# A change to a kernel

A Trainium2 kernel in Tile. Each change is traced through the code before it is run; then its result is given, and at the end why.

## The inputs

From the reference program:

~~~python
D_MODEL = 1024
BATCH = 1
SEQ = 256
DEPTH = 1
N_META = 16
ATTN_HEADS = 4
ATTN_HEAD_DIM = 64
ATTN_VALUE_DIM = 2 * ATTN_HEAD_DIM
ATTN_WIDTH = ATTN_HEADS * ATTN_VALUE_DIM
CONV_WIDTH = D_MODEL - ATTN_WIDTH
CONV_K = 3
MIX_WIDTH = ATTN_WIDTH + CONV_WIDTH
IN_PROJ_WIDTH = 3 * ATTN_WIDTH + 3 * CONV_WIDTH
N_EXPERTS = 16
EC_CAPACITY_FACTOR = 2
D_FF_EXPERT = 2 * D_MODEL
ROPE_THETA = 10000.0
Q_BLOCK = 128
NORM_EPS = 1e-6
N_BRANCHES = 4
BRANCH_WIDTH = 512
D_FF = 4 * D_MODEL
DN_HEADS = 4
DN_HEAD_DIM = 128
DN_CONV = 4
DN_CHUNK = 64
MLA_HEADS = 4
MLA_Q_RANK = 256
MLA_KV_RANK = 128
MLA_NOPE = 128
MLA_ROPE = 64
MLA_V = 128
MLA_QK_DIM = MLA_NOPE + MLA_ROPE
SG_GROUPS = 4
SG_GROUP_DIM = 128
SG_CHUNK = 128
FOX_HEADS = 4
FOX_HEAD_DIM = 128
D_IN = sum(IN_SPLITS)
_drawn_inputs = setup_inputs
def setup_inputs(seed=0):
    out = dict(first_inputs(seed))
    for name, value in second_inputs(seed + 1).items():
        if name != "x":
            out[name + "_2"] = value
    return out
def setup_inputs(seed=0):
    import zlib
    import numpy as np
    out = dict(_drawn_inputs(seed))
    spreads = {}
    factors = {'lambda_q1': 8.0,
     'attn_subln_g': 3.729,
     'ffn_norm_g': 3.964,
     'mla_q_norm_g_2': 6.351,
     'mla_kv_norm_g_2': 3.432,
     'mla_qk_q_g_2': 6.075,
     'mla_qk_k_g_2': 6.016,
     'fox_q_norm_g_2': 4.181,
     'fox_k_norm_g_2': 4.613,
     'dn_out_norm_g_2': 3.466,
     'sg_v_norm_g_2': 4.938,
     'sg_b_s_2': 3.411}
    for name, (base, spread) in spreads.items():
        noise = np.random.default_rng([zlib.crc32(name.encode()), seed]).standard_normal(out[name].shape)
        drawn = base * np.exp(spread * noise) if base else spread * noise
        out[name] = __import__('jax').numpy.asarray(drawn.astype(out[name].dtype))
    for name, factor in factors.items():
        out[name] = (out[name] * factor).astype(out[name].dtype)
    return out
~~~

## The kernel

This version passes the check below. Parts that the changes do not touch are left out, as marked.

~~~python
from contextlib import ExitStack, nullcontext
import numpy as np
import concourse.bass as bass
import concourse.tile as tile
from concourse import mybir
F32 = mybir.dt.float32
F32R = mybir.dt.float32r
BF = mybir.dt.bfloat16
I32 = mybir.dt.int32
AF = mybir.ActivationFunctionType
ALU = mybir.AluOpType
AX = mybir.AxisListType
PSUM = bass.MemoryType.PSUM
EPS = 1e-6
NE = 16
CAP = 34
L1 = 272
TT = ((128, 16), (128, 144), (16, 0))
MR = 48
CONST = {}
def _consts():
    f = np.float32
    out, at = [], 0
    def put(name, a):
        nonlocal at
        a = np.asarray(a, f)
        full = np.zeros((128, a.shape[1]), f)
        full[: a.shape[0]] = a
        CONST[name] = (at, a.shape[1], a.shape[0])
        out.append(full)
        at += a.shape[1]
    i = np.arange(128)
    put("ident", np.eye(128))
    rot = np.zeros((128, 128))
    for b in range(0, 128, 64):
        for j in range(32):
            rot[b + 32 + j, b + j] = -1.0
            rot[b + j, b + 32 + j] = 1.0
    put("rot", rot)
# ... lines 40 to 44 left out
    put("tri", (i[:, None] <= i[None, :]))
    put("ones", np.ones((128, 128)))
    put("iota", np.broadcast_to(np.arange(1, CAP + 1, dtype=f), (128, CAP)))
    return np.concatenate(out, axis=1)
CONSTS1 = _consts()
class Ctx:
    holds = []
def persistent(g, ctx):
    tc, nc = g.tc, g.nc
    g.slots, g.nchunk = [], -1
    g.ws, g.nsplit = [], -1
    g.cst = ctx.enter_context(tc.tile_pool(name="cst", bufs=1))
    g.ident = g.cst.tile([128, 128], F32, name="ident")
# ... lines 58 to 64 left out
def load_ident(g):
    at, n, _ = CONST["ident"]
    g.nc.scalar.dma_start(g.ident, g.I["consts"][:, at : at + n])
def load_const(g, pool, name, tag=None, eng=None):
    at, n, rows = CONST[name]
    t = pool.tile([rows, n], F32, tag=tag or "c_" + name, name="c_" + name)
    (eng or g.nc.sync).dma_start(t, g.I["consts"][:rows, at : at + n])
    return t
class Split:
    def __init__(self, tiles, per, cols):
        self.tiles, self.per, self.cols = tiles, per, cols
    def __getitem__(self, ix):
        p, k = ix[0], ix[1]
        if self.cols:
            lo = ix[2].start
            i = lo // self.per
            return self.tiles[i][p, k, lo - i * self.per : ix[2].stop - i * self.per]
        return self.tiles[k // self.per][(p, k % self.per) + tuple(ix[2:])]
def load(g, src, a, b, loads=1):
    nc = g.nc
    g.nchunk += 1
    pool = g.slots[g.nchunk % len(g.slots)]
    r = pool.tile([128, 2048], F32, tag="raw", name="raw")
    rv = r[:, : a * b].rearrange("p (a b) -> p a b", a=a)
    for i in range(loads):
# ... lines 90 to 98 stand in the diff
    else:
# ... lines 100 to 123 stand in the diff
    r = pool.tile([128, n], F32, tag=tag, name="rs_r")
    ins = nc.vector.tensor_scalar(t[:rows], ss[:rows], 1.0 / width, EPS, op0=ALU.mult, op1=ALU.add)
    nc.gpsimd.tensor_tensor(r[:rows], t[:rows], g.nhalf[:rows, :n], op=ALU.pow)
    return (r, ins) if first else r
def keep_warm(g, n, ins, p):
    z = g.ident.bitcast(BF)
    with g.tc.issue_after(ins.ins):
        for _ in range(n):
            g.nc.tensor.matmul(p[:, :256], z[:, 0:128], z, start=True, stop=True)
def block1(g):
    tc, nc, I = g.tc, g.nc, g.I
    lam_init = 0.8 - 0.6
    tw = dict(reuse_waits="tile")
    p1 = g.cl.enter_context(tc.tile_pool(name="p1", bufs=1))
    cM = ExitStack()
    w = cM.enter_context(tc.tile_pool(name="w_1", bufs=2, side="right"))
    g.ws, g.nsplit = [w], -1
    px = cM.enter_context(tc.tile_pool(name="px", bufs=1, side="right"))
    x2 = p1.tile([MR, 1024], F32, name="x2")
    xin = [g.h[:, 0], g.h[:, 1], x2]
    vec = p1.tile([128, 21], F32, name="vec")
    cw, fg = vec[:, 0:12].rearrange("p (j k) -> p j k", j=3), vec[:, 12:20]
    convh = px.tile([128, 4, L1], F32R, name="convh")
    convl = px.tile([128, 4, L1], F32R, name="convl")
    hT = px.tile([128, 8, L1], F32, name="hT")
    qT = px.tile([128, 4, L1], F32, tag="qT", name="qT")
    kT = px.tile([128, 4, L1], F32, tag="kT", name="kT")
    with ExitStack() as cA:
        sm = cA.enter_context(tc.tile_pool(name="sm1", bufs=4))
        pA = cA.enter_context(tc.tile_pool(name="pA", bufs=1))
        wA = cA.enter_context(tc.tile_pool(name="wA", bufs=2))
        w3 = cA.enter_context(tc.tile_pool(name="w3", bufs=2))
        ps = cA.enter_context(tc.tile_pool(name="psA", bufs=2, space=PSUM))
        pt = cA.enter_context(tc.tile_pool(name="psT", bufs=2, space=PSUM))
        pz = cA.enter_context(tc.tile_pool(name="psZ", bufs=1, space=PSUM))
        pa = cA.enter_context(tc.tile_pool(name="psO", bufs=2, space=PSUM))
# ... lines 160 to 173 stand in the diff
        xh = pA.tile([128, 8, L1], F32R, name="xh")
        xl = pA.tile([128, 8, L1], F32R, name="xl")
        mg = p1.tile([128, 8], F32, name="mg")
        vr = pA.tile([21, 128], F32, name="vr")
        vv = pA.tile([128, 3, 4, 128], F32, name="vv")
        ucv = pA.tile([128, 4, L1 + 2], F32, name="ucv")
        osb = [pA.tile([128, 4, 128], F32, name=f"osb{i}") for i in range(2)]
        osm = pA.tile([128, 128], F32, name="osm")
        R = pA.tile([128, L1], F32, name="R")
        R2 = pA.tile([128, L1], F32, name="R2")
        ones = pA.tile([128, 128], F32, name="ones1")
        zero = wA.tile([128, 128], F32, tag="aT", name="zero")
        nc.vector.memset(zero, 0.0)
        nc.gpsimd.memset(ones, 1.0)
# ... lines 188 to 233 stand in the diff
                    nc.vector.tensor_scalar(
                        dg[i][:rows, :rows], g.ident[:rows, :rows], r[:rows, i : i + 1], None, op0=ALU.mult
                    )
            with tc.issue_after(mm.ins):
                for i, (rows, col) in enumerate(TT):
                    nc.tensor.matmul(p[:, col : col + rows], ones[:rows], dg[i][:rows, :rows], start=True, stop=True)
            nc.vector.tensor_copy(R, p[:, :L1])
            for t in (cos, sin):
                nc.gpsimd.tensor_tensor(t, t, R, op=ALU.mult)
            nc.gpsimd.tensor_tensor(R2, R, R, op=ALU.mult)
            return r
        def rope(dst, p, scale):
            s = w3.tile([128, L1], F32, tag="rs_s", name="rope_s")
            nc.scalar.activation(s, p[:, :L1], AF.Copy, scale=scale)
            rp = pt.tile([128, 512], F32, tag="pt", name="rope_r")
            nc.tensor.matmul(rp[:, :L1], rot, s, start=True, stop=True)
# ... lines 250 to 253 left out
        def softmax_T(s, rows):
# ... lines 255 to 258 left out
            for j in range(2):
                nc.scalar.activation(
                    e[:rows, j], s[:rows, j, :L1], AF.Exp, bias=nm[:rows, j : j + 1], accum_out=sums[:rows, j : j + 1]
# ... lines 262 to 270 left out
            p = pa.tile([128, 512], F32, tag="pt", name="aT_p")
            for kt, (kr, kc) in enumerate(TT):
                nc.tensor.transpose(p[:kr, kt * 128 : kt * 128 + rows], a1[:rows, kc : kc + kr], g.ident[:rows, :rows])
# ... lines 274 to 278 left out
        def attend(h):
            for i, (rows, col) in enumerate(TT[:2]):
                s = pz.tile([128, 2, 512], F32, tag="pz", name="scores")
                for j in range(2):
                    nc.tensor.matmul(
                        s[:rows, j, :L1],
                        qT[64 * j : 64 * j + 64, h, col : col + rows],
                        kT[64 * j : 64 * j + 64, h, :],
# ... lines 287 to 290 left out
                o = pa.tile([128, 512], F32, tag="pt", name="o_p")
                for kt, (kr, kc) in enumerate(TT):
# ... lines 293 to 295 left out
                nc.scalar.activation(osb[i][:, h], o[:rows, :128], AF.Copy)
        def attend_meta():
            s = pz.tile([128, 2, 512], F32, tag="pz", name="scores")
            nc.vector.memset(s[:, :, :L1], 0.0)
            for h in range(4):
                for j in range(2):
                    nc.tensor.matmul(
                        s[32 * h : 32 * h + 16, j, :L1],
                        qT[64 * j : 64 * j + 64, h, 0:16],
                        kT[64 * j : 64 * j + 64, h, :],
# ... lines 306 to 309 left out
            o = pa.tile([128, 512], F32, tag="pt", name="o_p")
            nc.vector.memset(o[:, :128], 0.0)
            for kt, (kr, kc) in enumerate(TT):
# ... lines 313 to 317 left out
            nc.scalar.activation(osm, o[:, :128], AF.Copy)
        def subln(src, n, col, rows):
            sq = wA.tile([128, 4, 128], F32, tag="e", name="osq")[:, :n]
            nc.gpsimd.tensor_tensor(sq, src, src, op=ALU.mult)
            ss = sm.tile([128, 4], F32, tag="oss", name="oss")
            nc.vector.tensor_reduce(ss[:, :n], sq, axis=AX.X, op=ALU.add)
            r = rstd(g, sm, ss[:, :n], 128, n, 128, tag=f"ors{n}")
            nc.vector.tensor_tensor(
                sq, src, r.rearrange("p (h o) -> p h o", o=1).to_broadcast([128, n, 128]), op=ALU.mult
            )
            p = pt.tile([128, 512], F32, tag="pt", name="mixT_p")
            for h in range(n):
                nc.tensor.transpose(p[:, h * 128 : h * 128 + 128], sq[:, h], g.ident)
            pv = p[:, : n * 128].rearrange("p (h t) -> p h t", h=4)[:, :, :rows]
            mh = atth[:, :, col : col + rows]
            nc.scalar.activation(mh, pv, AF.Copy, scale=sub8)
            nc.vector.scalar_tensor_tensor(
                attl[:, :, col : col + rows], pv, sub8, mh.bitcast(F32), op0=ALU.mult, op1=ALU.subtract
            )
        def vblock(b, p):
            s = w3.tile([128, L1], F32, tag="rs_s", name="v_s")
            nc.scalar.activation(s, p[:, :L1], AF.Copy)
            q = pt.tile([128, 512], F32, tag="pt", name="v_p")
            for i, (rows, col) in enumerate(TT):
                nc.tensor.transpose(q[:rows, i * 128 : i * 128 + 128], s[:, col : col + rows], g.ident)
            nc.vector.tensor_tensor(
                vv[:, 0:2, b],
                q[:, 0:256].rearrange("p (a b) -> p a b", a=2),
                r[:, 0:2].rearrange("p (h o) -> p h o", o=1).to_broadcast([128, 2, 128]),
                op=ALU.mult,
# ... lines 348 to 360 stand in the diff
            nc.vector.tensor_copy(vec, p[:, 0:21])
            nc.vector.tensor_scalar(sub8, vec[:, 20:21], 1.0 - lam_init, None, op0=ALU.mult)
            lp = wA.tile([128, 2, 64], F32, tag="e", name="lp")
            nc.vector.tensor_tensor(lp, lamv[:, 0::2], lamv[:, 1::2], op=ALU.mult)
            ls = pA.tile([128, 2], F32, name="ls")
            nc.vector.tensor_reduce(ls, lp, axis=AX.X, op=ALU.add)
            le = pA.tile([128, 2], F32, name="le")
            nc.scalar.activation(le, ls, AF.Exp)
            nc.vector.tensor_tensor(nlam, le[:, 1:2], le[:, 0:1], op=ALU.subtract)
            nc.vector.tensor_scalar(nlam, nlam, -lam_init, None, op0=ALU.add)
        lamv = pA.tile([128, 4, 64], F32, name="lamv")
        kinds = {"q": 0, "k": 512, "v": 1024, "x": 1536, "b": 2048, "c": 2560}
# ... lines 373 to 402 stand in the diff
                    rope(kT[:, b], p, 1.0)
                elif kd == "v":
                    vblock(b, p)
# ... lines 406 to 411 stand in the diff
                    u = ucv[:, b, 1 : L1 + 1]
                    nc.vector.tensor_tensor(u, p[:, :L1], u, op=ALU.mult)
                    nc.gpsimd.tensor_tensor(u, u, R2, op=ALU.mult)
                else:
                    t = w3.tile([128, L1], F32, tag="rs_s", name="cv")
                    nc.scalar.activation(t, ucv[:, b, 0:L1], AF.Copy, scale=cw[:, 0, b : b + 1])
                    for tap in (1, 2):
                        nc.vector.scalar_tensor_tensor(
                            t, ucv[:, b, tap : tap + L1], cw[:, tap, b : b + 1], t, op0=ALU.mult, op1=ALU.add
                        )
                    nc.gpsimd.tensor_tensor(t, t, R, op=ALU.mult)
# ... lines 423 to 433 stand in the diff
    g.Sg = rx.tile([128, 2, 8, 64], F32, name="Sg")
    nc.gpsimd.memset(g.xg, 0.0)
    nc.gpsimd.memset(g.Sg, 0.0)
    g.S = rx.tile([128, 2, 8, CAP], F32R, name="S")
    g.Sm = rx.tile([MR, 8, CAP], F32R, name="Sm")
    g.pos = rx.tile([128, 3, NE], F32, tag="pos", name="pos")
    g.aff = aff = rx.tile([128, 3, NE], F32, tag="aff", name="aff")
    with ExitStack() as c1:
        pB = c1.enter_context(tc.tile_pool(name="pB", bufs=1, **tw))
        po = c1.enter_context(tc.tile_pool(name="psO", bufs=2, space=PSUM, **tw))
        pt = c1.enter_context(tc.tile_pool(name="psR", bufs=4, space=PSUM, **tw))
# ... lines 445 to 447 left out
        nc.vector.tensor_tensor(gw, gw, fg.rearrange("p (k o) -> p k o", o=1).to_broadcast([128, 8, NE]), op=ALU.mult)
        tri = pB.tile([128, 128], BF, name="tri")
        trim = pB.tile([16, MR], BF, name="trim")
        one = pB.tile([128, 128], BF, name="one")
        nc.vector.tensor_copy(tri, trif)
        nc.vector.memset(trim, 0.0)
        nc.vector.tensor_copy(trim[:, 0:16], trif[:16, :16])
        nc.vector.tensor_copy(trim[:, 32:48], trif[:16, :16])
        nc.vector.memset(one, 1.0)
        four = pB.tile([128, NE], F32, name="four")
        nc.vector.tensor_tensor(four, g.ident[:, 0:NE], g.ident[:, 32 : 32 + NE], op=ALU.add)
        for a in (64, 96):
            nc.vector.tensor_tensor(four, four, g.ident[:, a : a + NE], op=ALU.add)
# ... lines 461 to 466 left out
        sqj = pB.tile([128, 256], BF, name="sqj")
        def logits(ds):
            ins = None
            for d in ds[::-1]:
                c = 32 * (d % 4)
                with tc.issue_after(ins.ins) if ins else nullcontext():
                    i = nc.tensor.matmul(lgT[c : c + NE, :L1], gw[:, d], hT[:, d], start=(d < 4), stop=(d > 3))
                ins = ins or i
        for c in range(4):
            cs = slice(c * 256, c * 256 + 256)
            wh, wl = chunk(g, I["w_out"][0][:, cs].rearrange("(k p) f -> p k f", p=128), 8, 256, cols=True)
            for j in range(2):
                d = 2 * c + j
                js = slice(j * 128, j * 128 + 128)
                o = po.tile([128, 512], F32, tag="po", name="wo_p")
                for n, k in enumerate((4, 5, 6, 7, 0, 1, 2, 3)):
                    mh, ml = (atth, attl) if k < 4 else (convh, convl)
                    nc.tensor.matmul(o[:, :L1], wh[:, k, js], mh[:, k % 4], start=(n == 0), stop=False)
                    nc.tensor.matmul(o[:, :L1], wh[:, k, js], ml[:, k % 4], start=False, stop=False)
                    nc.tensor.matmul(o[:, :L1], wl[:, k, js], mh[:, k % 4], start=False, stop=(n == 7))
                nc.vector.tensor_tensor(hT[:, d], o[:, :L1], hT[:, d], op=ALU.add)
            if c:
                logits(((0, 1, 2, 3), (4, 5), (6, 7))[c - 1])
            p = pt.tile([128, 512], F32, tag="pt", name="h_p")
            pm = pt.tile([128, 512], F32, tag="pt", name="hm_p")
            for j in range(2):
                d = 2 * c + j
                hm3 = pB.tile([128, MR], F32, tag="hm3", bufs=2, name="hm3")
                nc.gpsimd.tensor_copy(hm3.rearrange("p (o t) -> p o t", o=3), mb(hT[:, d, 0:16], 3))
                for i, (rows, col) in enumerate(TT[:2]):
                    u = p[:, i * 256 + j * 128 : i * 256 + j * 128 + 128]
                    nc.tensor.transpose(u, hT[:, d, col : col + rows], g.ident)
                nc.tensor.transpose(pm[:MR, j * 128 : j * 128 + 128], hm3, g.ident)
# ... lines 500 to 502 left out
            for i in range(3):
                rows, src = (MR, pm[:MR, :256]) if i == 2 else (128, p[:, i * 256 : i * 256 + 256])
                last = nc.scalar.activation(sqj[:rows], src, AF.Square, accum_out=ss[:rows, i, c : c + 1])
            if c < 3:
                nc.vector.tensor_copy(g.h[:, :, cs], p.rearrange("p (t f) -> p t f", t=2))
                nc.vector.tensor_copy(x2[:, cs], pm[:MR, :256])
        for i, (rows, col) in enumerate(TT):
            ins = nc.tensor.matmul(tok[:rows, i], lgs[:, col : col + rows], four, start=True, stop=True)
        warm(g.W[0], ins)
        cM.close()
        if g.dbg and "h1" in g.dbg:
            nc.sync.dma_start(g.dbg["h1"][0:16], x2[0:16])
# ... lines 515 to 526 left out
        r, ins = rstd(g, pB, ss3, 128, 3, 1024, tag="r3", first=True)
        nc.vector.tensor_reduce(nb, tok, axis=AX.X, op=ALU.max)
        nc.vector.tensor_tensor(z, tok, b3(nb), op=ALU.subtract)
        ins = nc.vector.tensor_tensor(z, z, b3(r), op=ALU.mult)
        with tc.issue_after(ins.ins):
            nc.vector.tensor_copy(g.h[:, :, cs], p.rearrange("p (t f) -> p t f", t=2))
        ins = nc.scalar.activation(aff, z, AF.Exp)
        with tc.issue_after(ins.ins):
            nc.scalar.activation(x2[:, cs], pm[:MR, :256], AF.Copy)
# ... lines 536 to 539 left out
        affT_p = pt.tile([128, 512], F32, tag="pt", name="affT_p")
        for i, (rows, col) in enumerate(TT):
            ins = nc.tensor.transpose(affT_p[:NE, col : col + rows], aff[:rows, i], g.ident[:rows, :rows])
        warm(g.W[1], ins)
        affT = pB.tile([NE, L1], F32, name="affT")
        sel = pB.tile([NE, L1], F32, name="sel")
        selm = pB.tile([NE, MR], F32, name="selm")
        m8 = pB.tile([NE, 8], F32, name="m8")
        for n in range(5):
            src = affT if n else affT_p[:NE, :L1]
            nc.vector.max(m8, src)
# ... lines 551 to 560 stand in the diff
            if i == 2:
                src, rows = selm, MR
            nc.tensor.transpose(p[:rows, i * NE : i * NE + NE], src, g.ident[:NE, :NE])
        st3 = pB.tile([128, 3, NE], BF, name="selT")
        nc.vector.tensor_copy(st3[:MR, 2], p[:MR, 2 * NE : 3 * NE])
        nc.vector.tensor_copy(st3[:, 0:2], p[:, : 2 * NE].rearrange("p (t e) -> p t e", t=2))
        pp = pt.tile([128, 512], F32, tag="pt", name="pos_p")
        nc.tensor.matmul(pp[:MR, 2 * NE : 3 * NE], trim, st3[:16, 2], start=True, stop=True)
        for i in range(2):
# ... lines 570 to 573 left out
            ins = nc.tensor.matmul(o, tri, st3[:, i], start=False, stop=True)
        warm(g.W[2], ins)
        ins = nc.vector.tensor_tensor(
            g.pos[:, 0:2], pp[:, : 2 * NE].rearrange("p (t e) -> p t e", t=2), st3[:, 0:2], op=ALU.mult
        )
        with tc.issue_after(ins.ins):
            nc.vector.tensor_tensor(g.pos[:MR, 2], pp[:MR, 2 * NE : 3 * NE], st3[:MR, 2], op=ALU.mult)
        g.hh, g.hl = [], []
        ph = c1.enter_context(tc.tile_pool(name="hs", bufs=2, side="right", **tw))
        for i in range(2):
            a = rt.tile([128, 1024], F32R, tag=f"hh{i}", name=f"hh{i}")
            b = rt.tile([128, 1024], F32R, tag=f"hl{i}", name=f"hl{i}")
            hs = ph.tile([128, 1024], F32, tag="hs", name="hs")
            with tc.issue_after(late):
                nc.scalar.activation(a, g.h[:, i], AF.Copy, scale=r[:, i : i + 1])
            with tc.issue_after(late):
                nc.scalar.activation(hs, g.h[:, i], AF.Copy, scale=r[:, i : i + 1])
            nc.gpsimd.tensor_tensor(b, hs, a.bitcast(F32), op=ALU.subtract)
            g.hh.append(a)
            g.hl.append(b)
        g.hm = rt.tile([MR, 1024], F32R, tag="hm", name="hm")
        ml = slice(32, 48)
        with tc.issue_after(late):
            nc.scalar.activation(g.hm, x2, AF.Copy, scale=r[:MR, 2:3])
        with tc.issue_after(late):
            nc.scalar.activation(x2[ml], x2[ml], AF.Copy, scale=r[ml, 2:3])
        nc.gpsimd.tensor_tensor(g.hm[ml], x2[ml], g.hm[ml].bitcast(F32), op=ALU.subtract)
def places(g, hf):
    nc = g.nc
    es = slice(hf * 8, hf * 8 + 8)
    io = g.iota.rearrange("p (o c) -> p o c", o=1)
    ps = g.pos[:, :, es].rearrange("p t (e o) -> p t e o", o=1)
    for i in range(3):
        rows = MR if i == 2 else 128
        nc.vector.tensor_tensor(
            g.Sm if i == 2 else g.S[:, i],
            io[:rows].to_broadcast([rows, 8, CAP]),
            ps[:rows, i].to_broadcast([rows, 8, CAP]),
            op=ALU.is_equal,
        )
def weigh(g, hf):
    es = slice(hf * 8, hf * 8 + 8)
    for i in range(2):
        ins = g.nc.gpsimd.tensor_tensor(
            g.Sg[:, i, :, 0:CAP],
            g.S[:, i].bitcast(F32),
            g.aff[:, i, es].rearrange("p (e o) -> p e o", o=1).to_broadcast([128, 8, CAP]),
# ... lines 621 to 623 left out
def gather(g, ps):
    nc = g.nc
    parts = [(h[i], g.S[:, i]) for i in range(2) for h in (g.hh, g.hl)] + [(g.hm, g.Sm)]
    for k in range(8):
        p = ps.tile([128, 512], F32, tag="mt", name="gat_p")
        o = p[:, : 8 * CAP]
        for n, (h, S) in enumerate(parts):
# ... lines 631 to 634 left out
        xg = g.xg[:, k, :, 0:CAP]
        if k % 2:
            nc.scalar.activation(xg, pv, AF.Copy, scale=g.fg[:, k : k + 1])
        else:
            nc.vector.tensor_scalar(xg, pv, g.fg[:, k : k + 1], None, op0=ALU.mult)
def moe(g, pc):
    tc, nc, I = g.tc, g.nc, g.I
    HALF = (slice(0, 64), slice(64, 128))
    with ExitStack() as c:
        wk = c.enter_context(tc.tile_pool(name="wkm", bufs=2))
        ps = c.enter_context(tc.tile_pool(name="psm", bufs=2, space=PSUM))
        def pair(p, x, w, first, last):
            for n in range(2):
                nc.tensor.matmul(p[HALF[n]], x, w[:, n * 512 : n * 512 + 512], start=first, stop=last)
        for e in range(g.NEXP):
            if e == 0:
                places(g, 0)
                gather(g, ps)
                last = weigh(g, 0)
            if e == min(8, g.NEXP - 1):
                with tc.issue_after(last.ins):
                    q2 = params2(g, pc)
            if e == min(10, g.NEXP - 1):
                with tc.issue_after(g.last.ins), tc.issue_after(g.lastv.ins):
                    params2_calc(g, q2, *(ps.tile([128, 512], F32, tag="mt", name="ws_p") for _ in range(2)))
            sT_p = ps.tile([128, 512], F32, tag="mt", name="sT_p")
            for i in range(2):
                for n in range(2):
                    nc.tensor.matmul(
                        sT_p[HALF[n], i * 128 : i * 128 + 128], g.Sg[:, i, e % 8], g.ident, start=True, stop=True
# ... lines 665 to 667 left out
            hT = wk.tile([128, 16, 64], F32, tag="hT", bufs=1, name="hT")
            for fh in range(2):
                for nm, weights in (("g", I["w_gate"]), ("u", I["w_up"])):
                    p = ps.tile([128, 512], F32, tag="p" + nm, bufs=1, name="p" + nm)
                    for kq in range(4):
                        w = load(
# ... lines 674 to 688 left out
                    pt = ps.tile([128, 512], F32, tag="mt", name="gT_p")
                    for j in range(4):
                        js = slice(j * 128, j * 128 + 128)
                        nc.tensor.transpose(pt[:, js], s[:, js], g.ident)
                    if nm == "g":
                        sl = wk.tile([128, 512], F32, tag="sl", name="sl")
                        nc.scalar.activation(sl, pt, AF.Silu)
                    else:
                        h = hT[:, fh * 8 : fh * 8 + 8].rearrange("p (n j) c -> p j n c", n=2)
                        pv, sv = (x.rearrange("p (j n c) -> p j n c", j=4, n=2) for x in (pt, sl))
                        nc.vector.tensor_tensor(h, sv, pv, op=ALU.mult)
            if e == 7:
                places(g, 1)
                gather(g, ps)
                last = weigh(g, 1)
            py = ps.tile([128, 512], F32, tag="py", bufs=2, name="py")
            for q in range(8):
                w = load(g, I["w_down"][0, e, q * 256 : (q + 1) * 256].rearrange("(k p) f -> p k f", p=128), 2, 1024)
                for kk in range(2):
                    K = q * 2 + kk
                    pair(py, hT[:, K], w[:, kk], K == 0, K == 15)
            ys = wk.tile([128, 512], F32, tag="s", name="ys")
            g.last = nc.scalar.activation(ys, py, AF.Copy)
            for i in range(2):
                pn = [ps.tile([128, 512], F32, tag="mt", name="cmb_p") for _ in range(2)]
# ... lines 714 to 722 left out
def _consts2():
    f = np.float32
    out, at = [], 0
    def put(name, a):
        nonlocal at
        a = np.asarray(a, f)
        CONST[name] = (at + CONSTS1.shape[1], a.shape[1], 128)
        out.append(np.broadcast_to(a, (128, a.shape[1])))
        at += a.shape[1]
# ... lines 732 to 747 left out
def params2(g, pool):
    nc, I = g.nc, g.I
    q = Ctx()
    dma = nc.sync.dma_start
    def row(name, src, n):
        t = pool.tile([128, n], F32, name="r_" + name)
        dma(t, src.broadcast_to([128, n]))
        return t
    q.inv = load_const(g, pool, "inv")
    q.tri0 = load_const(g, g.rt, "tri", tag="hh1")
    q.rows = g.rt.tile([98, 128], F32, tag="hl0", name="p_rows")
# ... lines 759 to 761 left out
    def vec(src):
        n = src.shape[0]
        dma(q.rows[q.n : q.n + n], src)
# ... lines 765 to 791 left out
    q.half = pool.tile([128, 2, 128], F32, name="half")
# ... lines 793 to 797 left out
def params2_calc(g, q, pw, pw2):
# ... lines 799 to 801 left out
    nc.tensor.transpose(pw[:, 0:98], q.rows, g.ident[:98, :98])
# ... lines 803 to 805 left out
    for gi in range(4):
        nc.tensor.transpose(pw2[:, gi * 128 : gi * 128 + 128], q.sgw[:, gi], g.ident)
    nc.vector.tensor_tensor(q.wsT, v4(pw2), mb(q.tri0), op=ALU.mult)
    nc.gpsimd.memset(q.half, 0.0)
    for c in range(2):
        nc.gpsimd.memset(q.half[64 * c : 64 * c + 64, c], 1.0)
# ... lines 812 to 820 left out
    c3 = float(np.float32(rest - c2))
    for c in (c1, c2, c3):
# ... lines 823 to 829 left out
def hb(ap, n=4):
    rows = ap.shape[0]
    return ap.rearrange("p (h o) -> p h o", o=1).to_broadcast([rows, n, 128])
def mb(ap, n=4):
    rows, c = ap.shape
    return ap.rearrange("p (o c) -> p o c", o=1).to_broadcast([rows, n, c])
def v4(ap, n=4):
    return ap.rearrange("p (h c) -> p h c", h=n)
BANK = dict(pj="pj", ml="pj", tr="pt", dl="pd", sg="pt", at="pa", ao="pa")
BANK["as"] = "pa"
BANKS = dict(pj=3, pt=2, pd=1, pa=2)
# ... lines 841 to 844 left out
def block2(g, q):
    tc, nc, I = g.tc, g.nc, g.I
    TS = [slice(0, 128), slice(128, 256)]
# ... lines 848 to 851 left out
    with ExitStack() as c0:
        sm = c0.enter_context(tc.tile_pool(name="sm2", bufs=3, **tw))
        raw_pool(g, c0, "raw_2", g.RAW2, side="right", **tw)
        g.ws, g.nsplit = [c0.enter_context(tc.tile_pool(name="w_2", bufs=4, side="right", **tw))], -1
# ... lines 856 to 858 left out
        px = c1.enter_context(tc.tile_pool(name="px2", bufs=1, **tw))
        cP = ExitStack()
        pq = {tag: cP.enter_context(tc.tile_pool(name=tag + "2", bufs=n, space=PSUM)) for tag, n in BANKS.items()}
        def bank(role, name):
            tag = BANK[role]
            return pq[tag].tile([128, 512], F32, tag=tag, name=name)
        xh = px.tile([128, 8, 256], F32R, name="x2h")
        xl = px.tile([128, 8, 256], F32R, name="x2l")
        def to_T(hn, gain, xh, xl, ptp):
            done = []
            for k in range(8):
                p = ptp("nT_p")
                for t in range(2):
                    nc.tensor.transpose(p[:, TS[t]], hn[t][:, k * 128 : (k + 1) * 128], g.ident)
                a = nc.scalar.activation(xh[:, k], p[:, :256], AF.Copy, scale=gain[:, k : k + 1])
                b = nc.vector.scalar_tensor_tensor(
                    xl[:, k], p[:, :256], gain[:, k : k + 1], xh[:, k].bitcast(F32), op0=ALU.mult, op1=ALU.subtract
                )
                done.append((a, b))
# ... lines 878 to 882 left out
        for n in range(2):
            ns = slice(n * 512, n * 512 + 512)
            for t in range(2):
                z = tn.tile([128, 512], BF, tag="z", name="f_z")
                e = nc.vector if n and t else nc.gpsimd
                hold1 = e.tensor_tensor(ys[t][:, ns], g.h[:, t, ns], fg[:, ns], op=ALU.mult)
# ... lines 889 to 895 left out
        hold2 = nc.vector.scalar_tensor_tensor(ms[:, 1], ms[:, 0], EPS, ms[:, 1], op0=ALU.mult, op1=ALU.add)
# ... lines 897 to 907 left out
        hv = {"1": hold1, "2": hold2, "3": hold4, "0": None}
        ha = {"1": getattr(g, "last", None), "2": hold3, "0": None}
        g.holds = [(ha[x], hv[y], nc.vector) for x, y in zip(*str(g.NH).split("9"))]
        to_T(hn, q.n1, xh, xl, lambda nm: bank("tr", nm))
        cN.close()
        W = I["w_in_2"][0]
# ... lines 914 to 931 left out
        def proj_A(col, n, done, ticks=g.TK):
            for c in range(0, n, 256):
                wh, wl = chunk(g, W[:, col + c : col + c + 256].rearrange("(k p) f -> p k f", p=128), 8, 256, cols=True)
                for j in range(2):
                    p = bank("pj", "pA_p")
                    o = p[:, :256]
                    js = slice(j * 128, j * 128 + 128)
# ... lines 939 to 944 left out
        def proj_B(col, n):
            ps = [bank("pj", "pB_p") for _ in range(2)]
            for kh in range(2):
                wh, wl = chunk(
# ... lines 949 to 960 left out
        pm = c1.enter_context(tc.tile_pool(name="mg2", bufs=1))
        mg = pm.tile([128, 8, 256], F32, name="merged")
        at, end = CONST["tri"][0], CONST["inv"][0]
        cs = pm.tile([128, end - at], F32, name="consts")
# ... lines 965 to 970 left out
        pD = c1.enter_context(tc.tile_pool(name="pD", bufs=1))
# ... lines 972 to 978 left out
        def slot(tag, shape, dt=F32):
# ... lines 980 to 987 left out
        def row_rstd(x, n, width, norm):
            sq = junk(width)
# ... lines 990 to 1011 left out
        qT = pD.tile([128, 4, 256], F32, tag="sC", name="dn_qT")
        kT = pD.tile([128, 4, 256], F32, tag="sA", name="dn_kT")
# ... lines 1014 to 1028 left out
        def delta():
# ... lines 1030 to 1042 left out
            for t in range(2):
                nc.tensor.matmul(gp[:, t * 4 : t * 4 + 4], q.bt, gg[:, t], start=True, stop=True)
                nc.tensor.matmul(gp[:, 8 + t * 4 : 12 + t * 4], q.bo, gg[:, t], start=True, stop=True)
                for c in range(2):
                    at = 16 + 8 * t + 4 * c
# ... lines 1048 to 1062 left out
            kd = pD.tile([128, 2, 4, 128], F32, name="kd")
# ... lines 1064 to 1180 left out
            for c in range(4):
# ... lines 1182 to 1208 left out
                for h in range(4):
                    hs = slice(h * 128, h * 128 + 128)
# ... lines 1211 to 1282 left out
        def latent_c():
            ml.cTh = slot("vn", [128, 3, 256], F32R)
            ml.cTl = slot("gu", [128, 3, 256], F32R)
            for t in range(2):
                y = heads("hml", "ml_y").rearrange("p h c -> p (h c)")[:, :384]
                ss = sm.tile([128, 2], F32, tag="ml_ss", name="ml_ss")
                src = abk[t][:, 8:392]
# ... lines 1290 to 1307 left out
        def latent_q():
            ml.qnT = slot("fq", [128, 4, 256])
            ml.qrT = slot("fB0", [128, 2, 256])
            wh, wl = chunk(g, I["mla_w_uq_2"][0].rearrange("(k p) f -> p k f", p=128), 2, 768)
# ... lines 1312 to 1332 left out
        def latent_k():
# ... lines 1334 to 1336 left out
            wh, wl = chunk(g, I["mla_w_ukv_2"][0].rearrange("(k p) f -> p k f", p=128), 1, 1024)
            for t in range(2):
# ... lines 1339 to 1353 left out
                sq = junk(128)
# ... lines 1355 to 1382 left out
        def fox_qk(col, dst, gn):
            ps = proj_B(col, 512)
# ... lines 1385 to 1390 left out
        def fox_v():
            ps = proj_B(4552, 256)
            for t in range(2):
                nc.scalar.activation(fx.v[:, t, 0:2], v4(ps[t][:, :256], 2), AF.Copy)
            ps = proj_B(4808, 260)
# ... lines 1396 to 1430 left out
        def spatial_v():
            sg.v = slot("vn", [128, 2, 4, 128])
            ps = proj_B(3016, 512)
# ... lines 1434 to 1476 left out
        def merge(br, a, b):
            bh, bl = br
            def branch(i, dq):
                wh, wl = chunk(
                    g, I["w_branch_2"][0, i, :, dq * 256 : dq * 256 + 256].rearrange("(k p) f -> p k f", p=128), 4, 256, cols=True
                )
                for j in range(2):
                    js = slice(j * 128, j * 128 + 128)
# ... lines 1485 to 1536 left out
        bb = new_branch()
# ... lines 1538 to 1540 left out
        ps = proj_B(1536, 512)
# ... lines 1542 to 1559 left out
        pj = c4.enter_context(tc.tile_pool(name="pj4", bufs=4 - g.PT, space=PSUM))
        ptn = c4.enter_context(tc.tile_pool(name="pt4", bufs=g.PT, space=PSUM))
        with ExitStack() as c3:
            po = c3.enter_context(tc.tile_pool(name="po", bufs=1, space=PSUM))
            acc = [[po.tile([128, 512], F32, name=f"wo2_{t}{n}") for n in range(2)] for t in range(2)]
            for kc in range(4):
                wh, wl = chunk(
                    g, I["w_out_2"][0, kc * 256 : kc * 256 + 256].rearrange("(k p) f -> p k f", p=128), 2, 1024
                )
                order = [(t, n, kk) for kk in range(2) for t in range(2) for n in range(2)]
# ... lines 1570 to 1586 left out
        if True:
# ... lines 1588 to 1593 left out
                keep_warm(g, g.W[4], ins, ptn.tile([128, 512], F32, tag="pt", name="warm"))
            done = to_T(
                [g.h[:, t] for t in range(2)], q.n2, fh, fl, lambda nm: ptn.tile([128, 512], F32, tag="pt", name=nm)
# ... lines 1597 to 1601 left out
            def ff1(f):
                wh, wl = chunk(g, I["w_ff1_2"][0, :, f * 256 : f * 256 + 256].rearrange("(k p) f -> p k f", p=128), 8, 256, cols=True)
                hs = []
                for j in range(2):
                    js = slice(j * 128, j * 128 + 128)
# ... lines 1607 to 1621 left out
            hs = ff1(0)
# ... lines 1623 to 1632 left out
            for f in range(16):
# ... lines 1634 to 1636 left out
                wh, wl = chunk(g, I["w_ff2_2"][0, f * 256 : f * 256 + 256].rearrange("(k p) f -> p k f", p=128), 2, 1024)
                order = [(j, t, n) for j in range(2) for t in range(2) for n in range(2)]
# ... lines 1639 to 1648 left out
                hs = nxt
# ... lines 1650 to 1654 left out
def body(tc, I, out, dbg=None, hin=None, nexp=NE, N1=12, N2=4, N3=2, W=1445102400, NH=112290033, HF=24, PT=2, LEAD=2, NA=0, TK=3, FP=1, SB=2, RAW2=3, H1=1, W0=16060600):
# ... lines 1656 to 1658 left out
    g.NH, g.HF, g.PT, g.LEAD, g.NA, g.TK, g.FP, g.first = NH, HF, PT, LEAD, NA, TK, FP, None
    g.tc, g.nc, g.I, g.out, g.dbg, g.NEXP, g.BRB = tc, tc.nc, I, out, dbg, nexp, 1
# ... lines 1661 to 1696 left out
def kernel(**inputs):
# ... lines 1698 to 1700 left out
    arrays, I = {}, {}
    for name in _INS + ["consts"]:
        a = CONSTS if name == "consts" else np.ascontiguousarray(inputs[name])
        arrays[f"in_{name}_dram"] = a
        I[name] = nc.dram_tensor(f"in_{name}_dram", a.shape, mybir.dt.from_np(a.dtype), kind="ExternalInput").ap()
# ... lines 1706 to 1710 left out
~~~

## The check

Each version is built for the chip and then run in the instruction-level simulator with its race detector on. The run must end, and the outputs must be finite and agree with the reference within bounds. A version can fail by a data race, a semaphore race, a deadlock, NaN or inf, wrong values, a read of memory that it has not written, or a refusal by the build. The simulator fills memory that was never written with NaN and refuses most reads of bytes that still belong to an earlier tile. Tile gives a tile its slot at its first write; tiles of one tag take their slots in the order in which the code first writes them, while other ready work may be reordered; a deadlock over slots is found when the kernel is built. The race detector takes semaphore waits and drains, with what follows from them, as order. Queue order serves between TensorE's matmuls and transposes, except in the row-tile case below; on another engine it does not order a compute instruction's write after an earlier compute instruction's read, whatever the distance. It also counts as data races, when nothing orders them, two engines on one PSUM bank and 32-partition quadrant, reads included; two matmuls from different row tiles of one tiling mode into one bank and quadrant; and two Pool instructions in which different Q7 cores both read or both write the same 16 partitions, the cores being counted from each operand's start partition. A wait on an engine's compute instruction covers its earlier compute instructions. Most reads of SBUF or PSUM bytes last written under another tensor's name are refused, padding included.

## Change 1, to the kernel above

~~~diff
--- before.py
+++ after.py
@@ -90,9 +90,8 @@
         ks = slice(i * a // loads, (i + 1) * a // loads)
         nc.sync.dma_start(rv[:, ks], src[:, ks])
     return rv
-def chunk(g, src, a, b, cols=False, loads=1):
-    nc = g.nc
-    rv = load(g, src, a, b, loads)
+def chunk(g, src, a, b, cols=False, rv=None):
+    rv = load(g, src, a, b) if rv is None else rv
     if cols:
         n, per = 2, b // 2
         xs = [rv[:, :, i * per : i * per + per] for i in range(2)]
@@ -100,24 +99,21 @@
         per = max(1, a // 2)
         n = a // per
         xs = [rv[:, i * per : i * per + per] for i in range(n)]
-    hs, ls = [], []
-    for x in xs:
-        aa, bb = x.shape[1], x.shape[2]
-        g.nsplit += 1
-        w = g.ws[g.nsplit % len(g.ws)]
-        h = w.tile([128, 1024], F32R, tag="wh", name="wh")[:, : aa * bb].rearrange("p (a b) -> p a b", a=aa)
-        l = w.tile([128, 1024], F32R, tag="wl", name="wl")[:, : aa * bb].rearrange("p (a b) -> p a b", a=aa)
-        ha, hv, ve = g.holds.pop(0) if g.holds else (None, None, nc.vector)
-        with g.tc.issue_after(ha.ins) if ha else nullcontext():
-            if ha == hv != None:
-                nc.vector.tensor_copy(h, x)
-            else:
-                g.lastw = nc.scalar.activation(h, x, AF.Copy)
-        with g.tc.issue_after(hv.ins) if hv else nullcontext():
-            ve.tensor_tensor(l, x, h.bitcast(F32), op=ALU.subtract)
-        hs.append(h)
-        ls.append(l)
+    hs, ls = zip(*(split(g, x)[:2] for x in xs))
     return Split(hs, per, cols), Split(ls, per, cols)
+def split(g, x):
+    nc = g.nc
+    aa, bb = x.shape[1], x.shape[2]
+    g.nsplit += 1
+    w = g.ws[g.nsplit % len(g.ws)]
+    h = w.tile([128, 1024], F32R, tag="wh", name="wh")[:, : aa * bb].rearrange("p (a b) -> p a b", a=aa)
+    l = w.tile([128, 1024], F32R, tag="wl", name="wl")[:, : aa * bb].rearrange("p (a b) -> p a b", a=aa)
+    ha, hv, ve = g.holds.pop(0) if g.holds else (None, None, nc.vector)
+    with g.tc.issue_after(ha.ins) if ha else nullcontext():
+        a = nc.scalar.activation(h, x, AF.Copy)
+    with g.tc.issue_after(hv.ins) if hv else nullcontext():
+        b = ve.tensor_tensor(l, x, h.bitcast(F32), op=ALU.subtract)
+    return h, l, a, b
 def rstd(g, pool, ss, rows, n, width, tag="rs", first=False):
     nc = g.nc
     t = pool.tile([128, n], F32, tag=tag + "t", name="rs_t")
@@ -160,14 +156,18 @@
         mgr = wA.tile([8, 128], F32, tag="aT", name="mgr")
         load_ident(g)
         nc.sync.dma_start(xin[0], I["x"][0, 0:128])
+        nc.scalar.dma_start(x2[0:16], I["meta_tokens"])
+        nc.sync.dma_start(xin[1], I["x"][0, 128:256])
         nc.scalar.dma_start(mgr, I["mix_norm_g"][0].rearrange("(k p) -> k p", p=128))
-        nc.sync.dma_start(xin[1], I["x"][0, 128:256])
-        nc.scalar.dma_start(x2[0:16], I["meta_tokens"])
+        w_in = I["w_in"][0].rearrange("(k p) f -> p k f", p=128)
+        w0 = load(g, w_in[:, :, 0:256], 8, 256, 2)
+        w1 = load(g, w_in[:, :, 512:768], 8, 256)
+        c3 = pA.tile([128, 128 + 2 * L1], F32, name="c3")
+        at = CONST["rot"][0]
+        nc.sync.dma_start(c3, I["consts"][:, at : at + 128 + 2 * L1])
         gw = p1.tile([128, 8, NE], F32, name="gw")
-        nc.scalar.dma_start(gw, I["w_router"][0].rearrange("(k p) e -> p k e", p=128))
-        trif = load_const(g, p1, "tri", eng=nc.scalar)
-        g.iota = load_const(g, p1, "iota", eng=nc.scalar)
-        c3 = pA.tile([128, 128 + 2 * L1], F32, name="c3")
+        trif = p1.tile([128, 128], F32, name="c_tri")
+        g.iota = p1.tile([128, CAP], F32, name="c_iota")
         rot, cos, sin = c3[:, 0:128], c3[:, 128 : 128 + L1], c3[:, 128 + L1 :]
         sub8 = pA.tile([128, 1], F32, name="sub8")
         nlam = pA.tile([128, 1], F32, name="nlam")
@@ -188,46 +188,72 @@
         nc.gpsimd.memset(ucv[:, :, 0:1], 0.0)
         nc.gpsimd.memset(ucv[:, :, L1 + 1 :], 0.0)
         zp = pz.tile([128, 2, 512], F32, tag="pz", name="ptx")
-        pk = [pool.tile([128, 512], F32, tag="pt", name="ptx") for pool in (pt, pt, pa, pa)]
-        pk += [zp[:, 0], zp[:, 1]] + [ps.tile([128, 512], F32, tag="ps", name="ptx") for _ in range(2)]
+        pk = [ps.tile([128, 512], F32, tag="ps", name="ptx") for _ in range(2)]
+        pk += [pool.tile([128, 512], F32, tag="pt", name="ptx") for pool in (pt, pt, pa, pa)]
+        pk += [zp[:, 0], zp[:, 1]]
         for _ in range(g.W0[0]):
             nc.tensor.matmul(pk[7][:, :256], zero.bitcast(BF)[:, :128], zero.bitcast(BF), start=True, stop=True)
+        sq = pA.tile([128, 1024], BF, name="sqx")
+        ssx = pA.tile([128, 3], F32, name="ssx")
+        nc.gpsimd.memset(ssx, 0.0)
+        sq0 = nc.scalar.activation(sq, xin[0], AF.Square, accum_out=ssx[:, 0:1])
+        def turn(i):
+            rows, col = TT[i]
+            for k in range(8):
+                nc.tensor.transpose(
+                    pk[k][:, col : col + rows], xin[i][:rows, k * 128 : (k + 1) * 128], g.ident[:rows, :rows]
+                )
+        turn(0)
         pm = pk[6]
         mgt = nc.tensor.transpose(pm[:, 504:512], mgr, g.ident[:8, :8])
         nc.vector.tensor_copy(mg, pm[:, 504:512])
-        sq = pA.tile([128, 1024], BF, name="sqx")
-        ssx = pA.tile([128, 3], F32, name="ssx")
-        nc.gpsimd.memset(ssx, 0.0)
-        nc.scalar.activation(sq, xin[0], AF.Square, accum_out=ssx[:, 0:1])
-        for i, (rows, col) in ((0, TT[0]), (2, TT[2])):
-            for k in range(8):
-                with tc.issue_after(mgt.ins):
-                    nc.tensor.transpose(
-                        pk[k][:, col : col + rows], xin[i][:rows, k * 128 : (k + 1) * 128], g.ident[:rows, :rows]
-                    )
-        rows, col = TT[1]
-        for k in range(8):
-            nc.tensor.transpose(pk[k][:, col : col + rows], xin[1][:, k * 128 : (k + 1) * 128], g.ident)
-            a = nc.scalar.activation(xh[:, k], pk[k][:, :L1], AF.Copy, scale=mg[:, k : k + 1])
-            lastl = nc.vector.scalar_tensor_tensor(
+        turn(2)
+        turn(1)
+        last = sq0, None
+        def one_after(eng, fn):
+            nonlocal last
+            with tc.issue_after(last[eng].ins) if last[eng] else nullcontext():
+                ins = fn()
+            last = (ins, last[1]) if eng == 0 else (last[0], ins)
+        def xsplit(k):
+            one_after(0, lambda: nc.scalar.activation(xh[:, k], pk[k][:, :L1], AF.Copy, scale=mg[:, k : k + 1]))
+            one_after(1, lambda: nc.vector.scalar_tensor_tensor(
                 xl[:, k], pk[k][:, :L1], mg[:, k : k + 1], xh[:, k].bitcast(F32), op0=ALU.mult, op1=ALU.subtract
-            )
-            if k == 3:
-                ins, g.holds = lastl, [(a, None, nc.gpsimd)]
-        g.holds.append((ins, ins, nc.vector))
-        last = a, lastl
+            ))
+        def keep(k):
+            if k % 2:
+                one_after(1, lambda: nc.vector.tensor_copy(hT[:, k], pk[k][:, :L1]))
+            else:
+                one_after(0, lambda: nc.scalar.activation(hT[:, k], pk[k][:, :L1], AF.Copy))
+        def wsplit(i):
+            nonlocal last
+            g.holds = [(last[0], last[1], nc.vector)]
+            h, l, a, b = split(g, w0[:, 4 * i : 4 * i + 4])
+            last = a, b
+            return h, l
+        for k in (0, 1, 2, 3):
+            xsplit(k)
+        w0a = wsplit(0)
+        for k in (0, 1):
+            keep(k)
+        for k in (4, 5, 6, 7):
+            xsplit(k)
+        w0b = wsplit(1)
+        w0 = Split([w0a[0], w0b[0]], 4, False), Split([w0a[1], w0b[1]], 4, False)
+        def square(i):
+            rows = TT[i][0]
+            one_after(0, lambda: nc.scalar.activation(
+                sq[:rows], xin[i][:rows], AF.Square, accum_out=ssx[:rows, i : i + 1]
+            ))
         def token_norm(mm):
-            with tc.issue_after(last[0].ins):
-                for i in (1, 2):
-                    rows = TT[i][0]
-                    ins = nc.scalar.activation(sq[:rows], xin[i][:rows], AF.Square, accum_out=ssx[:rows, i : i + 1])
-            with tc.issue_after(ins.ins):
-                for k in (6, 0, 2, 4):
-                    nc.scalar.activation(hT[:, k], pk[k][:, :L1], AF.Copy)
+            keep(2)
+            keep(3)
+            square(1)
+            square(2)
+            for k in (5, 7, 4, 6):
+                keep(k)
             p = pt.tile([128, 512], F32, tag="pt", name="R_p")
             with tc.issue_after(last[1].ins):
-                for k in (7, 1, 3, 5):
-                    nc.vector.tensor_copy(hT[:, k], pk[k][:, :L1])
                 r = rstd(g, pA, ssx, 128, 3, 1024, tag="rx")
                 dg = [wA.tile([128, 128], F32, tag=t, name="r_dg") for t in ("e", "e", "aT")]
                 for i, (rows, col) in enumerate(TT):
@@ -348,13 +374,16 @@
             )
             nc.vector.tensor_scalar(vv[:16, 2, b], q[:16, 256:384], r[:16, 2:3], None, op0=ALU.mult)
         def small_loads():
-            at = CONST["rot"][0]
-            nc.sync.dma_start(c3, I["consts"][:, at : at + 128 + 2 * L1])
             nc.sync.dma_start(vr[0:12], I["conv_w"][0].rearrange("j (k p) -> (j k) p", p=128))
             nc.sync.dma_start(vr[12:20], I["ffn_norm_g"][0].rearrange("(k p) -> k p", p=128))
             nc.sync.dma_start(vr[20:21], I["attn_subln_g"])
             for i, n in enumerate(("lambda_q1", "lambda_k1", "lambda_q2", "lambda_k2")):
                 nc.sync.dma_start(lamv[:, i], I[n].broadcast_to([128, 64]))
+        def late_loads():
+            nc.sync.dma_start(gw, I["w_router"][0].rearrange("(k p) e -> p k e", p=128))
+            for t, n in ((trif, "tri"), (g.iota, "iota")):
+                at, cols, rows = CONST[n]
+                nc.sync.dma_start(t, I["consts"][:rows, at : at + cols])
         def small_math():
             p = pt.tile([128, 512], F32, tag="pt", name="vec_p")
             nc.tensor.transpose(p[:, 0:21], vr, g.ident[:21, :21])
@@ -373,30 +402,40 @@
         order = [(kd, hf) for hf in range(2) for kd in "qkv"] + [(kd, hf) for hf in range(2) for kd in "cxb"]
         for kd, hf in order:
             base = kinds[kd] + hf * 256
-            first = (kd, hf) == order[0]
-            wh, wl = chunk(
-                g,
-                I["w_in"][0][:, base : base + 256].rearrange("(k p) f -> p k f", p=128),
-                8,
-                256,
-                cols=not first,
-                loads=2 if first else 1,
-            )
-            if first:
+            nth = order.index((kd, hf))
+            if nth == 0:
+                wh, wl = w0
+                pq = [ps.tile([128, 512], F32, tag="ps", name="proj_p") for _ in range(2)]
+                for half in range(2):
+                    for w, x in ((wh, xh), (wh, xl), (wl, xh)):
+                        for j in range(2):
+                            for k in range(4 * half, 4 * half + 4):
+                                ins = nc.tensor.matmul(
+                                    pq[j][:, :L1], w[:, k, j * 128 : j * 128 + 128], x[:, k],
+                                    start=(k == 0 and w is wh and x is xh), stop=(k == 7 and w is wl),
+                                )
+                r = token_norm(ins)
+            else:
+                wh, wl = chunk(g, w_in[:, :, base : base + 256], 8, 256, cols=True, rv=w1 if nth == 1 else None)
+            if nth == 1:
                 small_loads()
-            if (kd, hf) == order[1]:
+            if nth == 4:
+                late_loads()
+            if nth == 2:
                 small_math()
             for j in range(2):
                 b = hf * 2 + j
-                p = ps.tile([128, 512], F32, tag="ps", name="proj_p")
-                js = slice(j * 128, j * 128 + 128)
-                terms = [(k, w, x) for k in range(8) for w, x in ((wh, xh), (wh, xl), (wl, xh))]
-                if first:
-                    terms.sort(key=lambda t: (t[1] is wl, t[2] is xl))
-                for n, (k, w, x) in enumerate(terms):
-                    ins = nc.tensor.matmul(p[:, :L1], w[:, k, js], x[:, k], start=(n == 0), stop=(n == 23))
-                if first and j == 0:
-                    r = token_norm(ins)
+                if nth == 0:
+                    p = pq[j]
+                else:
+                    p = ps.tile([128, 512], F32, tag="ps", name="proj_p")
+                    js = slice(j * 128, j * 128 + 128)
+                    for k in range(8):
+                        for w, x in ((wh, xh), (wh, xl), (wl, xh)):
+                            nc.tensor.matmul(
+                                p[:, :L1], w[:, k, js], x[:, k], start=(k == 0 and x is xh and w is wh),
+                                stop=(k == 7 and w is wl),
+                            )
                 if kd == "q":
                     rope(qT[:, b], p, 0.125)
                 elif kd == "k":
@@ -406,6 +445,11 @@
                     attend(b)
                     if b == 3:
                         attend_meta()
+                        atth = px.tile([128, 4, L1], F32R, tag="qT", name="atth")
+                        attl = px.tile([128, 4, L1], F32R, tag="kT", name="attl")
+                        subln(osm.rearrange("p (o c) -> p o c", o=1), 1, 0, 16)
+                        for i in range(2):
+                            subln(osb[i], 4, TT[i][1], 128)
                 elif kd == "c":
                     nc.scalar.activation(ucv[:, b, 1 : L1 + 1], p[:, :L1], AF.Copy)
                 elif kd == "x":
@@ -423,11 +467,6 @@
                     nc.vector.tensor_tensor(t, p[:, :L1], t, op=ALU.mult)
                     nc.scalar.activation(convh[:, b], t, AF.Copy)
                     nc.vector.tensor_tensor(convl[:, b], t, convh[:, b].bitcast(F32), op=ALU.subtract)
-        atth = px.tile([128, 4, L1], F32R, tag="qT", name="atth")
-        attl = px.tile([128, 4, L1], F32R, tag="kT", name="attl")
-        subln(osm.rearrange("p (o c) -> p o c", o=1), 1, 0, 16)
-        for i in range(2):
-            subln(osb[i], 4, TT[i][1], 128)
     g.nslot2 and raw_pool(g, g.cl, "raw_l", g.nslot2, **tw)
     g.rx = rx = g.cl.enter_context(tc.tile_pool(name="rx", bufs=1, **tw))
     g.xg = rx.tile([128, 8, 8, 64], F32, name="xg")
@@ -551,10 +590,8 @@
             if n == 4:
                 nc.vector.memset(m8[:, CAP - 32 :], -1.0)
             nc.vector.match_replace(affT, m8, src, -1.0)
-        nc.vector.tensor_scalar(sel, affT, 0.0, None, op0=ALU.is_lt)
-        nc.vector.tensor_scalar(
-            selm.rearrange("p (o t) -> p o t", o=3), mb(affT[:, 0:16], 3), 0.0, None, op0=ALU.is_lt
-        )
+        nc.scalar.activation(sel, affT, AF.Relu, scale=-1.0)
+        nc.scalar.activation(selm.rearrange("p (o t) -> p o t", o=3), mb(affT[:, 0:16], 3), AF.Relu, scale=-1.0)
         p = pt.tile([128, 512], F32, tag="pt", name="sel_p")
         for i, (rows, col) in enumerate(TT):
             src = sel[:, col : col + rows]
~~~

### Trace

1. Hunks in order.
 - `chunk`: drops `loads`, gains `rv`; its body moves to `split`, which returns `h, l, a, b` and drops the `ha == hv` vector-copy branch and `g.lastw`. Tags `raw`, `wh`, `wl`.
 - Input DMAs: reordered; raw tiles `w0`, `w1` and `c3` load early; `gw`, `trif`, `g.iota` become bare tiles.
 - `pk`: now takes the two `ps` banks first, then `pt`, `pt`, `pa`, `pa`, then the two `pz` banks. `xsplit`, `keep`, `wsplit` and `square` chain ScalarE and VectorE through `last`.
 - `token_norm`: evacuation order changes.
 - `small_loads` loses `c3`; `late_loads` is new.
 - Main loop: the first projection runs in two halves on `pq[0]`, `pq[1]`.
 - `atth`, `attl` and the `subln` calls move to the end of `attend_meta`.
 - `sel`, `selm`: Relu on ScalarE.

2. `split` and `Split`. `wsplit(0)` passes `w0[:, 0:4]`, shape [128, 4, 256], 1024 elements, which fits `w.tile([128, 1024])`. `Split([..], 4, False)` maps k = 5 to tile 1, index 1, which holds raw k = 5. Is `w0` rebound too early? `w0 = Split(...), Split(...)` comes after `wsplit(1)`, so both calls see the raw tile. For other callers, `zip(*...)` over two items (or one, with a = 1) gives the tuples that `Split` indexes.

3. Holds. `g.holds = [(last[0], last[1], nc.vector)]` is popped by the one `split` inside `wsplit`, leaving an empty list, so none leaks to nth 1. In block2, NH "112290033" splits to "1122" and "0033", giving pairs (1,0), (1,0), (2,3), (2,3). The removed branch would matter only if `hold3` and `hold4` were one instruction; their lines are left out. So are any readers of `g.lastw`; no printed line reads it. No printed caller passes `loads` any more.

4. Early DMAs. `load(g, w_in[:, :, 0:256], 8, 256, 2)` writes k 0..3 and then 4..7. The order of `nchunk` is still w0, w1, then nth 2. If the raw slots were few, would `w1` block something that it needs? `xin[0]` and `xin[1]` precede it on the sync queue, and the reads of `w0` depend on nothing behind it. `c3` sits behind it, but is first needed in `token_norm` and `rope`. No cycle.

5. Transposes. `turn(0)`, `mgt`, the copy to `mg`, `turn(2)`, `turn(1)`. Columns 16..143, 0..15 and 144..271 fill `pk[k][:, :L1]` before `xsplit(k)` reads it. `mgt` writes columns 504..511 of `pk[6]`, while VectorE reads that bank before `turn(2)` writes it again. The earlier form held later transposes behind `mgt`; without it, is a PSUM collision possible? Within one tensor, Tile serializes any same-bank pair of two engines, so this is ordered. Each transpose is complete in itself, so cleared bits lose no sum.

6. The chains. ScalarE: `sq0`, xh0..xh3, wh part 0, keep(0), xh4..xh7, wh part 1, keep(2), the squares, keep(4), keep(6). VectorE: xl0..xl3, wl part 0, keep(1), xl4..xl7, wl part 1, keep(3), keep(5), keep(7), then rstd. Every edge runs to an earlier traced instruction of the same engine, so no cycle arises. `keep(0)` on ScalarE and `xl0` on VectorE both read bank `pk[0]`: read against read counts as a collision, as the Trainium skill's PSUM page states. The same Tile bank tracking orders it. `zp[:, 0]` and `zp[:, 1]` are separate 2 KiB banks.

7. PSUM slots. `pq[0]` reuses the slot of `pk[0]`. Its readers are xsplit(0) and keep(0), both traced before the matmuls; keep(0) is issued after w0's first split. `pq[1]` likewise waits for keep(1). `R_p` takes `pk[2]`'s slot, and keep(2) is traced before it. The first `rope_r` takes `pk[3]`'s, released by keep(3). `scores` waits for keep(6) and keep(7), `aT_p` for the `pa` banks. None of those evacuations depends on the new tiles.

8. Accumulation. Half 0: (wh, xh) j = 0, k 0..3 with start at k = 0; j = 1 the same in the other bank; then (wh, xl) and (wl, xh) with start False. Half 1: k 4..7, no start; stop at (wl, k = 7). That is 24 terms per bank, 12 per half, one `first_mm` each. The skill's PSUM page warns that a second `first_mm` in a bank and quadrant loses the sum of a group still open there; here the two groups are in different banks. In later trips start holds only for k = 0, wh, xh, and stop for wl, k = 7: right.

9. The loop `for w, x in ...` rebinds `w`, the pool variable. Does a later `w.tile` break? `g.ws = [w]` already holds the pool, and `cM` owns its closing; no printed later line of `block1` uses `w` as the pool.

10. Norm statistics. `ssx` is cleared by `memset` before `sq0`; `square(2)` writes rows 0..15 of column 2, leaving zeros below, so rstd stays finite. `last[1]` at `rstd` is keep(7). The dg tiles use "e", "e", "aT"; the third takes a slot of `mgr` or `zero`, whose readers, `mgt` and the matmuls before `turn(0)`, are traced earlier.

11. Small parameters. `vr` and `lamv` load at nth 1; `small_math` runs at nth 2 before its j loop, hence before the first `attend` reads `nlam`. `sub8` is written there too. `late_loads` at nth 4 writes all of `gw`, `trif` and `g.iota`; their readers stand after the loop, in the `c1` section or, for `g.iota`, in `places`. `CONST["tri"]` and `CONST["iota"]` have 128 rows, widths 128 and 34, matching the tiles.

12. `atth` under tag "qT", one buffer, inside the loop. Could qT or kT be read after it? nth 5 is the last v; the c, x and b trips use `ucv`, `convh`, `convl`. `attend(3)` and `attend_meta` are traced earlier, so the slot is released only after them. The `subln` columns are 0..15, 16..143, 144..271: complete. `osb` has heads 0..3 by b = 3, and `osm` is written by `attend_meta`. The closure in `subln` finds `atth` bound before the call.

13. Relu selection. `match_replace` puts exactly -1.0, so Relu(1.0) = 1; unselected values come from Exp and are positive, giving 0. At n = 4, `m8[:, 2:]` = -1 replaces -1 by -1, so 4·8 + 2 = 34 picks stay. Input and output are SBUF fp32 on 16 partitions; a stride-0 read is a plain access pattern. The skill's ScalarE page lists relu in every table set with budget 1. Zero and one are exact in BF16 afterwards.

14. Weighing. No printed line yields a race, a cycle, a missing write or a wrong index. The riskiest new access is the first matmul into `pq[0]` on `pk[0]`'s slot, closed by `for k in (0, 1): keep(k)` standing before it. Left-out readers of `g.lastw` or of `w` remain the residual doubt. The forecast is a pass.

Verdict before the run: it passes the check (chance of passing: 86 in 100).

### Result

The version passed the check.

## Why change 1 passed

A near version read memory that it had not written, or went out of bounds:

~~~text
RuntimeError: Attempt to read data for sbuf tensor nlam_125 (id: 24) accessed memory that's uninitialized
~~~

From that version to this one:

~~~diff
--- before.py
+++ after.py
@@ -418,9 +418,9 @@
             else:
                 wh, wl = chunk(g, w_in[:, :, base : base + 256], 8, 256, cols=True, rv=w1 if nth == 1 else None)
-            if nth == 3:
+            if nth == 1:
                 small_loads()
-            if nth == 5:
+            if nth == 4:
                 late_loads()
-            if nth == 4:
+            if nth == 2:
                 small_math()
             for j in range(2):
~~~

The most fragile place is the writer of `nlam`. The trips run q, k, v, q, k, v, so `nth == 2` is the first v trip, and its j loop calls `attend(b)` with b = 0. `if nth == 2: small_math()` stands before that loop, so `nlam` is computed first. `if nth == 1: small_loads()` comes a trip earlier and fills `lamv` and `vr`, from which `small_math` works.

The near version called `small_loads` at trip 3 and `small_math` at trip 4. The v trip with heads 0 and 1 had then already run, and the message reports a read of uninitialized `nlam`. The reader is likely the softmax in `attend`, whose lines are left out. The rule comes from the message: for most reads, bytes must be written before they are read. Tile takes its dependencies from the code's order, so it cannot make a reader wait for a write traced later.

`late_loads` moved from trip 5 to 4, but no printed reader of `gw`, `trif` or `g.iota` stands before the section after the loop, so that move likely did not matter.

On a chip. No chip run of this version is shown, and a pass in the simulator leaves that open.

The trace in hindsight. The forecast was right. Step 11 decided it: it placed `small_loads` at trip 1 and `small_math` at trip 2, "before the first `attend` reads `nlam`", which is the order that the near version breaks. Recounted and sound are the 24 terms per bank, the 34 picks, the slot order of `pk`, and the columns 0..15, 16..143 and 144..271. No step that the forecast rests on is false; step 1 is loose, since `atth`, `attl` and the `subln` calls stand in the loop after the call `attend_meta()`, not inside that function, as step 12 has it. Step 11 rested on left-out lines for the read of `nlam`; the near version's message confirms that the tensor is read when its math comes at trip 4. The pass settles for the checker step 3's doubt over `g.lastw` and the hold pairs, and step 9's over the rebound `w`. Step 14 named the `pq[0]` slot as riskiest, though the near run failed at `nlam`.

To carry over. When loads and small computations are moved between trips of an unrolled loop, list which trip first calls each reader, closures included, and check that the writing call stands before it in code order.
